# A change to a kernel

A Trainium2 kernel in raw Bass. Each change is traced through the code before it is run; then its result is given, and at the end why.

## The inputs

From the reference program:

~~~python
D_MODEL = 1024
BATCH = 1
SEQ = 512
DEPTH = 2
DEC_BATCH = 8
DEC_SEQ = 8
PAST_LEN = 2048
PAGE_SIZE = 128
HEAD_DIM = 64
N_MIXERS = 4
H_A = D_MODEL // (N_MIXERS * HEAD_DIM)
H_B = D_MODEL // (N_MIXERS * HEAD_DIM)
H_C = D_MODEL // (N_MIXERS * HEAD_DIM)
H_D = D_MODEL // (N_MIXERS * HEAD_DIM)
MIX_WIDTH = (H_A + H_B + H_C + H_D) * HEAD_DIM
DK_B = HEAD_DIM // 2
GLA_RANK = 16
GLA_TAU = 16.0
CHUNK = 64
Q_BLOCK = 128
ROPE_THETA = 500000.0
ROPE_DIMS = HEAD_DIM // 4
DILATIONS = ((128, 1), (512, 4), (2048, 16))
MAX_WINDOW = 2048
SB_BIAS_INIT = -6.0
D_FF = 2 * D_MODEL
EPS = 1e-6
PROJ_SIZES = (
    H_A * HEAD_DIM, H_A * HEAD_DIM, H_A * HEAD_DIM, H_A, H_A, H_A * HEAD_DIM,
    H_B * DK_B, H_B * DK_B, H_B * HEAD_DIM, H_B * HEAD_DIM, GLA_RANK,
    H_C * HEAD_DIM, H_C * HEAD_DIM, H_C * HEAD_DIM,
    H_D * HEAD_DIM, H_D * HEAD_DIM, H_D * HEAD_DIM,
)
N_IN = sum(PROJ_SIZES)
kernel_name = "hybrid_mlstm_gla_dilated_stickbreak_decoder_step"
~~~

The reference program's inputs, by name, type and shape:

~~~text
x_prompt: float32 [1, 512, 1024]
x_sample: float32 [8, 8, 1024]
cache_sb_k: float32 [2, 160, 128, 4, 64]
cache_sb_v: float32 [2, 160, 128, 4, 64]
page_table: int32 [8, 16]
cache_win_k: float32 [2, 8, 2048, 4, 64]
cache_win_v: float32 [2, 8, 2048, 4, 64]
state_mlstm_c: float32 [2, 8, 4, 64, 64]
state_mlstm_n: float32 [2, 8, 4, 64]
state_mlstm_m: float32 [2, 8, 4]
state_gla_s: float32 [2, 8, 4, 32, 64]
g_ffn1_pre: float32 [2, 1024]
w_ffn1_in: float32 [2, 1024, 4096]
w_ffn1_out: float32 [2, 2048, 1024]
g_ffn1_post: float32 [2, 1024]
g_mix_pre: float32 [2, 1024]
w_in: float32 [2, 1024, 3352]
b_ig: float32 [2, 4]
b_fg: float32 [2, 4]
g_head_a: float32 [2, 256]
w_gla_a2: float32 [2, 16, 128]
b_gla_a: float32 [2, 128]
g_head_b: float32 [2, 256]
b_sb: float32 [2, 4]
w_out: float32 [2, 1024, 1024]
g_mix_post: float32 [2, 1024]
g_ffn2_pre: float32 [2, 1024]
w_ffn2_in: float32 [2, 1024, 4096]
w_ffn2_out: float32 [2, 2048, 1024]
g_ffn2_post: float32 [2, 1024]
~~~

## The kernel

This version passes the check below. Parts that the changes do not touch are left out, as marked.

~~~python
from contextlib import ExitStack, contextmanager
import numpy as np
import concourse.bass as bass
from concourse import mybir
ALU = mybir.AluOpType
ACT = mybir.ActivationFunctionType
AX = mybir.AxisListType
F32 = mybir.dt.float32
I32 = mybir.dt.int32
F32R = mybir.dt.float32r
D_MODEL = 1024
SEQ = 512
DEPTH = 2
DEC_BATCH = 8
DEC_SEQ = 8
PAST_LEN = 2048
PAGE = 128
N_PAGES = PAST_LEN // PAGE
N_POOL = DEC_BATCH * N_PAGES * 5 // 4
# ... lines 20 to 31 left out
P = 128
# ... lines 33 to 37 left out
TILES = PT_TILES + 1
# ... lines 39 to 45 left out
NEAR = DILATIONS[1][0]
FAR_TILES = (PAST_LEN - NEAR) // (2 * P)
WIN_TILES = FAR_TILES + NEAR // P
UT = 4
SG = 4
GROUPS = DEC_BATCH // SG
# ... lines 52 to 54 left out
def constants():
    f = np.float32
    c = {}
    c["ident"] = np.eye(P, dtype=f)
    p = np.arange(P)
    u = np.arange(SEQ)
    def log_count(delta):
# ... lines 62 to 67 stand in the diff
    s = np.arange(NS)
    same = s[:, None] // DEC_SEQ == s[None, :] // DEC_SEQ
    ok = same & (s[None, :] >= s[:, None])
    c["s_turned_mask"] = np.where(ok, 0, NEG).astype(f)
    c["s_gla_mask"] = ok.astype(f)
    rs, rh, rq = p // (H * DEC_SEQ), p // DEC_SEQ % H, p % DEC_SEQ
    row = np.zeros((P, WIN_TILES * P), f)
    for t in range(WIN_TILES):
        if t < FAR_TILES:
            pos = t * 2 * P + p // 8 * 16 + p % 8
        else:
            pos = PAST_LEN - NEAR + (t - FAR_TILES) * P + p
        row[:, t * P:(t + 1) * P] = log_count(PAST_LEN + rq[:, None] - pos[None, :])
    c["s_win_mask"] = row
    g = np.arange(GROUPS)
    mine = (g[:, None, None] * SG + rs[None, :, None]) == (s // DEC_SEQ)[None, None, :]
# ... lines 84 to 96 left out
    c["keep_b"] = np.repeat(np.where(start, 0, 1)[None], P, 0).astype(f)
    q = np.arange(DEC_BATCH // 2)
    req = 2 * q[None, :] + (p // HD)[:, None]
    c["pair_tokens"] = (req[:, :, None] == (s // DEC_SEQ)[None, None, :]).astype(f)
    c["pair_last"] = ((req.T[None] * DEC_SEQ + DEC_SEQ - 1) == s[:, None, None]).astype(f)
    c["token_request"] = ((s // DEC_SEQ)[:, None] == np.arange(DEC_BATCH)[None, :]).astype(f)
    c["request_tokens"] = np.repeat(c["token_request"].T[None], P, 0).copy()
    c["gla_head"] = ((p // DK_B)[:, None] == np.arange(H)[None, :]).astype(f)
    c["gla_cols"] = np.repeat(c["gla_head"], HD, axis=1)
    inv = np.float32(THETA) ** (-np.arange(ROPE_HALF, dtype=f) / np.float32(ROPE_HALF))
    pos = np.concatenate([np.arange(SEQ), PAST_LEN + np.arange(NS) % DEC_SEQ, np.zeros(P - NS)]).astype(f)
    ang = (pos[:, None] * inv[None, :].astype(f)).astype(f)
    for name, fn in (("cos", np.cos), ("sin", np.sin)):
        c[name] = fn(ang).astype(f).reshape(TILES, P, ROPE_HALF).transpose(1, 0, 2).copy()
# ... lines 111 to 119 stand in the diff
        with st2:
            block = st2.enter_context(nc.Block())
            yield S, sb, block
        nums = sorted(s.num for s in S.values())
        while nums:
            run = 1
            while run < len(nums) and nums[run] == nums[0] + run:
                run += 1
            nc.all_engine_barrier(sems_to_clear=range(nums[0], nums[0] + run))
            nums = nums[run:]
# ... lines 130 to 145 left out
WEIGHT_SEMS = "raw_loaded0 raw_loaded1 w_hi w_lo chunk_done "
def weight_buffers(sb, raw=None):
    return dict(raw=raw if raw is not None else sb("w_raw", [P, 2, SLOT]),
                hi=sb("w_hi", [P, 2, SLOT], F32R), lo=sb("w_lo", [P, 2, SLOT], F32R))
# ... lines 150 to 162 left out
PRE_SEMS = "pre_gain_loaded rms_done inv_done normed turned h_hi h_lo "
def pre_buffers(sb, work):
    return dict(gain=sb("gain", [P, D_MODEL]), rms=sb("pre_rms", [P, TILES]), inv=sb("pre_inv", [P, TILES]),
                normed=work.rearrange("p (s n) -> p s n", s=2),
                hi=sb("h_hi", [P, KC, NT], F32R), lo=sb("h_lo", [P, KC, NT], F32R))
# ... lines 168 to 181 left out
def pre_vector(dve, E, S, W, B):
# ... lines 183 to 186 left out
    for t in range(TILES + 1):
        if t < TILES:
# ... lines 189 to 191 left out
            dve.scalar_tensor_tensor(B["normed"][:r, t % 2, :], E["x"][:r, t, :], B["inv"][:r, t:t + 1],
                                     B["gain"][:r, :], ALU.mult, ALU.mult).then_inc(S["normed"], 1)
# ... lines 194 to 213 left out
POST_SEMS = "post_gain_loaded half_done y_squares y_gained y_base y_rms y_inv added x_squares "
# ... lines 215 to 253 left out
    return dict(squares=sb("y_squares", [P, 2, TILES]), base=sb("y_base", [P, TILES]), rms=sb("y_rms", [P, TILES]),
                inv=sb("y_inv", [P, TILES]))
# ... lines 256 to 282 left out
def post_vector(dve, E, S, W, Y, y, gain, nk, base):
    for h in range(2):
# ... lines 285 to 288 left out
        for t, r in enumerate(ROWS):
            dve.wait_ge(S["y_squares"], TILES * h + t + 1)
            dve.tensor_tensor(y[:r, h, t * 512:(t + 1) * 512], E["ps"][:r, t, 0:512], gain[:r, h * 512:(h + 1) * 512],
                              ALU.mult).then_inc(S["y_gained"], 1)
            if h == 1:
# ... lines 294 to 298 left out
                dve.scalar_tensor_tensor(xt, y[:r, :, t * 512:(t + 1) * 512], Y["inv"][:r, t:t + 1], xt,
                                         ALU.mult, ALU.add).then_inc(S["added"], 1)
# ... lines 301 to 308 left out
def ffn(nc, E, l, name, g_pre, w_in, w_out, g_post):
    sems = PRE_SEMS + POST_SEMS + WEIGHT_SEMS + "unit_done silu_done a_done a_hi a_lo"
    WORK = 3 * D_MODEL
    with stage(nc, name, sems) as (S, sb, block):
# ... lines 313 to 325 left out
        def _(sp):
            sp.dma_start(B["gain"][:], layer_row(g_pre, l)).then_inc(S["pre_gain_loaded"], 16)
            def load(slot, n):
                dst = W["raw"][:, slot].rearrange("p (b c f) -> p b c f", b=2, c=KC)
                for b in range(2):
                    sp.dma_start(dst[:, b], w_v[:, b, :, bass.ds(n * P, P)]).then_inc(raw_sem(S, slot), 16)
            load(0, 0)
            load(1, 1)
            with sp.Fori(1, FF // 2) as i:
                for slot in range(2):
                    weight_room(sp, S, 2 * i + slot)
                    load(slot, 2 * i + slot)
            sp.wait_ge(S["normed"], TILES)
            sp.dma_start(B["gain"][:], layer_row(g_post, l)).then_inc(S["post_gain_loaded"], 16)
            post_sync(sp, S, W, w_out, l, FF, FF)
# ... lines 341 to 368 left out
        def _(act):
            pre_scalar(act, E, S, B, lambda n: split_scalar(act, S, W, n, n, 0, False))
            def two_chunks(i, first):
                for slot in range(2):
                    for half in range(2):
                        k = 2 * slot + half
                        if half == 0:
                            act.wait_ge(S["unit_done"], 2 * i + slot + 1)
                        else:
                            act.wait_ge(S["chunk_done"], 2 * i + slot + 1)
                        if not first:
                            act.wait_ge(S["a_lo"], 4 * i + k - 3)
                        act.activation(gate[:, k, :], E["ps"][:, 2 * k, 0:HALF], ACT.Silu).then_inc(S["silu_done"], 1)
                        act.wait_ge(S["a_done"], 4 * i + k + 1)
                        act.activation(a_part(a_hi, i, k), gate[:, k, :], ACT.Copy).then_inc(S["a_hi"], 1)
                    split_scalar(act, S, W, slot, 2 * i + slot + 2, i + 1, True)
            two_chunks(0, True)
            with act.Fori(1, FF // 2) as i:
                two_chunks(i, False)
            post_scalar(act, E, S, W, Y, y_scratch, x_scratch, FF, FF)
        @block.vector
        def _(dve):
            pre_vector(dve, E, S, W, B)
            with dve.Fori(0, FF // 2) as i:
                for slot in range(2):
                    for half in range(2):
                        k = 2 * slot + half
                        dve.wait_ge(S["silu_done"], 4 * i + k + 1)
                        dve.tensor_tensor(gate[:, k, :], gate[:, k, :], E["ps"][:, 2 * k + 1, 0:HALF],
                                          ALU.mult).then_inc(S["a_done"], 1)
                        dve.wait_ge(S["a_hi"], 4 * i + k + 1)
                        dve.tensor_tensor(a_part(a_lo, i, k), gate[:, k, :], a_part(a_hi, i, k).bitcast(F32),
                                          ALU.subtract).then_inc(S["a_lo"], 1)
                    split_vector(dve, S, W, slot, 2 * i + slot + 2)
            post_vector(dve, E, S, W, Y, y, B["gain"], FF, FF)
BLOCKS = (
# ... lines 405 to 417 left out
def project(nc, E, M, l, g_pre, w_in, O):
    sems = PRE_SEMS + WEIGHT_SEMS + "unit_done act_out dve_out ones_set"
    KH = KC // 2
    GATE_COL = W4
    with stage(nc, "pr", sems) as (S, sb, block):
# ... lines 423 to 425 left out
        units = []
# ... lines 427 to 436 left out
        chunks = 2 * len(BLOCKS)
        @block.sync
        def _(sp):
            sp.dma_start(B["gain"][:], layer_row(g_pre, l)).then_inc(S["pre_gain_loaded"], 16)
            for b, (kind, parts) in enumerate(BLOCKS):
                for hc in range(2):
# ... lines 443 to 447 left out
                    if b == 1:
                        (at, src, width), = parts
                        sp.dma_start(dst[:, :, at:at + width], w_v[:, cs, src:src + width]).then_inc(raw_sem(S, hc), 16)
                        for row, part, width in ((GATE_I, "ai", H), (GATE_F, "af", H), (LOWRANK, "blr", RANK)):
                            at = GATE_COL + row
                            sp.dma_start(dst[:, :, at:at + width], w_v[:, cs, COL[part]:COL[part] + width]).then_inc(
                                raw_sem(S, hc), 16)
                    else:
# ... lines 456 to 458 left out
                        for at, src, width in parts:
                            sp.dma_start(dst[:, :, at:at + width], w_v[:, cs, src:src + width]).then_inc(
# ... lines 461 to 516 left out
        def _(act):
            def split(n):
                act.wait_ge(raw_sem(S, n), raw_count(n))
                act.activation(W["hi"][:, n], W["raw"][:, n], ACT.Copy).then_inc(S["w_hi"], 1)
            pre_scalar(act, E, S, B, split)
            for n in range(2, chunks + 2):
                if n < chunks:
                    act.wait_ge(raw_sem(S, n % 2), raw_count(n))
                    act.wait_ge(S["chunk_done"], n - 1)
                    act.activation(W["hi"][:, n % 2], W["raw"][:, n % 2], ACT.Copy).then_inc(S["w_hi"], 1)
                if n % 2 == 1:
                    for u in numbers[(n - 2) // 2]:
                        if u % 2 == 0:
                            unit_wait(act, u)
                            for out, src, scale in copies(u):
                                ins = act.activation(out, src, ACT.Copy, scale=scale)
                            ins.then_inc(S["act_out"], 1)
        @block.vector
        def _(dve):
            dve.memset(M["VA"][:, :, :, HD:HD + 1], 1.0).then_inc(S["ones_set"], 1)
            pre_vector(dve, E, S, W, B)
            for n in range(2, chunks + 2):
                if n < chunks:
                    split_vector(dve, S, W, n % 2, n)
                if n % 2 == 1:
                    for u in numbers[(n - 2) // 2]:
                        if u % 2 == 1:
                            unit_wait(dve, u)
                            for out, src, scale in copies(u):
                                if scale == 1.0:
                                    ins = dve.tensor_copy(out, src)
                                else:
                                    ins = dve.tensor_scalar(out, src, scale, None, ALU.mult)
                            ins.then_inc(S["dve_out"], 1)
HEAD_SEMS = "squared ssq_done root_done root_inv_done head_scaled head_gated head_turned head_out "
def head_vector(dve, S, B, h, gate):
    n = len(PARTS)
    for rs, ts in PARTS:
        dve.tensor_tensor(B["sq"][rs, ts], h[rs, ts], h[rs, ts], ALU.mult).then_inc(S["squared"], 1)
    dve.wait_ge(S["squared"], n)
    for rs, ts in PARTS:
        dve.tensor_reduce(B["ssq"][rs, ts, :], B["sq"][rs, ts].rearrange("p t (h d) -> p t h d", h=H), AX.X,
                          ALU.add).then_inc(S["ssq_done"], 1)
# ... lines 560 to 563 left out
    for rs, ts in PARTS:
        hv = h[rs, ts].rearrange("p t (h d) -> p t h d", h=H)
        dve.tensor_tensor(hv, hv, B["ssq"][rs, ts, :].unsqueeze(3).to_broadcast(list(hv.shape)),
                          ALU.mult).then_inc(S["head_scaled"], 1)
    dve.wait_ge(S["head_scaled"], n)
    for rs, ts in PARTS:
        dve.tensor_tensor(h[rs, ts], h[rs, ts], gate[rs, ts], ALU.mult).then_inc(S["head_gated"], 1)
# ... lines 571 to 578 left out
        for pair in range(2):
# ... lines 580 to 586 left out
        for pair in range(2):
# ... lines 588 to 591 left out
    return dict(sq=sb("sq", [P, TILES, W4]), ssq=sb("ssq", [P, TILES, H]))
def mlstm(nc, E, M, l, I, O, C):
    sems = HEAD_SEMS + ("consts state bias gains dve_step act_step pe_step dve_to_act act_to_dve dve_to_pe "
# ... lines 595 to 598 left out
    with stage(nc, "ml", sems) as (S, sb, block):
# ... lines 600 to 688 left out
        units = [(h, c) for h in range(H) for c in range(TILES)]
# ... lines 690 to 891 left out
def gla(nc, E, M, l, I, O, C):
    NCH = SEQ // CHUNK
    sems = HEAD_SEMS + ("consts params states cleared dve_step low_ready pre_done pre_out y_ready act_to_dve "
# ... lines 895 to 897 left out
    with stage(nc, "gl", sems) as (S, sb, block):
# ... lines 899 to 931 left out
        def chunks(x):
# ... lines 933 to 935 left out
        def _(sp):
            for dst, n in ((keep, "keep_b"), (mask, "gla_mask"), (s_mask, "s_gla_mask"), (head, "gla_head"),
                           (head_cols, "gla_cols"), (req_tok, "request_tokens"), (tok_req, "token_request")):
                sp.dma_start(dst[:], C[n]).then_inc(S["consts"], 16)
            sp.dma_start(w2[:], I["w_gla_a2"][bass.ds(l, 1)].rearrange("o r n -> (o r) n")).then_inc(S["params"], 16)
            sp.dma_start(bias[:], layer_col(I["b_gla_a"], l)).then_inc(S["params"], 16)
            sp.dma_start(gain[:], layer_row(I["g_head_b"], l)).then_inc(S["params"], 16)
            sp.wait_ge(S["cleared"], 2)
            for h in range(H):
                sp.dma_start(s_state[h * DK_B:(h + 1) * DK_B, :, h * HD:(h + 1) * HD],
                             I["state_gla_s"][bass.ds(l, 1), :, h].rearrange("o r d e -> d (o r) e")).then_inc(S["states"], 16)
            n = 0
            sp.wait_ge(S["state_new"], NCH)
            for h in range(H):
                sp.dma_start(O["p_gla_s"][bass.ds(l, 1), 0, h].rearrange("o d e -> (o d) e"),
                             state[h * DK_B:(h + 1) * DK_B, NCH, h * HD:(h + 1) * HD]).then_inc(S["stored"], 16)
            sp.wait_ge(S["s_state_new"], DEC_BATCH)
            for h in range(H):
                sp.dma_start(O["s_gla_s"][bass.ds(l, 1), :, h].rearrange("o r d e -> d (o r) e"),
                             s_state[h * DK_B:(h + 1) * DK_B, :, h * HD:(h + 1) * HD]).then_inc(S["stored"], 16)
            sp.wait_ge(S["stored"], 16 * 2 * H)
        @block.vector
        def _(dve):
            step = stepper(dve, S["dve_step"])
            dve.memset(state[:, 0, :], 0.0).then_inc(S["cleared"], 1)
            dve.memset(s_state[:], 0.0).then_inc(S["cleared"], 1)
# ... lines 962 to 965 left out
            for half in range(2):
                dve.tensor_scalar(y[:, half * HALF:(half + 1) * HALF], ps[:, half, 0:HALF], bias[:, 0:1], None,
                                  ALU.add).then_inc(S["y_ready"], 1)
# ... lines 969 to 980 left out
            for n, (dst, x, e) in enumerate(((qi, BQ, y), (qq, BQ, e1), (kk, BK, mid), (kd, BK, rest))):
                dve.wait_ge(S["exps_done"], n + 1)
                dve.tensor_tensor(dst[:], M["TR"][:, x, :], e[:], ALU.mult).then_inc(S["factors_ready"], 1)
# ... lines 984 to 986 left out
            def spread_query(t):
# ... lines 988 to 990 left out
                dve.tensor_tensor(qh[:, t % 2, :, 0:r], qq[:, tok(t)].unsqueeze(1).to_broadcast([P, H, r]),
                                  head[:].unsqueeze(2).to_broadcast([P, H, r]), ALU.mult).then_inc(S["query_ready"], 1)
            spread_query(0)
            for t, r in enumerate(ROWS):
# ... lines 995 to 1000 left out
                dve.tensor_tensor(att[:r, t % 2, :, 0:r], ps[:r, t % 2, 0:H * r].rearrange("p (h t) -> p h t", h=H),
                                  mk.unsqueeze(1).to_broadcast([r, H, r]), ALU.mult).then_inc(S["att_ready"], 1)
                dve.wait_ge(S["keys_turned"], t + 1)
                dve.tensor_copy(kdt[:r, t, :], ps[:r, 2 + t % 2, 0:P]).then_inc(S["keys_ready"], 1)
                if t < PT_TILES:
                    for j in range(2):
# ... lines 1007 to 1009 left out
                        dve.scalar_tensor_tensor(state[:, c + 1, :], state[:, c, :], whole[:, c:c + 1], upd[:],
                                                 ALU.mult, ALU.add).then_inc(S["state_new"], 1)
                        dve.wait_ge(S["state_new"], c + 1)
            dve.tensor_tensor(s_qi[:], qi[:, SEQ:NT].unsqueeze(1).to_broadcast([P, DEC_BATCH, NS]), req_tok[:],
                              ALU.mult).then_inc(S["s_query_ready"], 1)
            dve.wait_ge(S["keys_ready"], TILES)
            dve.tensor_tensor(s_kd[:], kdt[:NS, PT_TILES, :].unsqueeze(1).to_broadcast([NS, DEC_BATCH, P]),
                              tok_req[:].unsqueeze(2).to_broadcast([NS, DEC_BATCH, P]), ALU.mult).then_inc(S["s_keys_ready"], 1)
            dve.wait_ge(S["out_done"], TILES)
            for s in range(DEC_BATCH):
                dve.wait_ge(S["s_update_done"], s + 1)
                step(dve.tensor_tensor(upd[:], ps[:, 4 + s % 2, 0:W4], head_cols[:], ALU.mult))
                dve.scalar_tensor_tensor(s_state[:, s, :], s_state[:, s, :], whole[:, NCH + s:NCH + s + 1], upd[:],
                                         ALU.mult, ALU.add).then_inc(S["s_state_new"], 1)
# ... lines 1024 to 1055 left out
        def _(pe):
# ... lines 1057 to 1073 left out
            for t, r in enumerate(ROWS):
# ... lines 1075 to 1090 left out
                if t < PT_TILES:
                    for j in range(2):
# ... lines 1093 to 1095 left out
                        else:
                            pe.wait_ge(S["cleared"], 1)
# ... lines 1098 to 1114 left out
def rotary(nc, E, M, l, O, C):
    with stage(nc, "ro", "consts dve_step turned_q turned_k act_out dve_out rotated") as (S, sb, block):
# ... lines 1117 to 1120 left out
        def _(sp):
            sp.dma_start(cos[:], C["cos"]).then_inc(S["consts"], 16)
            sp.dma_start(sin[:], C["sin"]).then_inc(S["consts"], 16)
        @block.vector
        def _(dve):
# ... lines 1126 to 1143 left out
            for n in range(2 * TILES):
                t, pair = n // 2, n % 2
                dve.wait_ge(S["turned_k"], n + 1)
                dve.tensor_copy(M["CKT"][:, pair, tok(t)], E["ps"][:, 2 + n % 2, 0:ROWS[t]]).then_inc(S["dve_out"], 1)
        @block.scalar
        def _(act):
            for n in range(2 * TILES):
                t, pair = n // 2, n % 2
                act.wait_ge(S["turned_q"], n + 1)
                act.activation(M["CQT"][:, pair, tok(t)], E["ps"][:, n % 2, 0:ROWS[t]], ACT.Copy,
                               scale=QK_SCALE).then_inc(S["act_out"], 1)
        @block.tensor
        def _(pe):
            pe.wait_ge(S["rotated"], 4)
            for n in range(2 * TILES):
                t, pair = n // 2, n % 2
                r = ROWS[t]
                if n >= 2:
                    pe.wait_ge(S["act_out"], n - 1)
                    pe.wait_ge(S["dve_out"], 3 * TILES + n - 1)
                pe.transpose(E["ps"][:, n % 2, 0:r], M["CQK"][:r, t, pair * P:(pair + 1) * P],
                             E["ident"][:r, :r]).then_inc(S["turned_q"], 1)
                pe.transpose(E["ps"][:, 2 + n % 2, 0:r], M["CQK"][:r, t, W4 + pair * P:W4 + (pair + 1) * P],
                             E["ident"][:r, :r]).then_inc(S["turned_k"], 1)
def prompt_attention(nc, E, M, l, kind, qT, kT, v, chunk, I, O, C):
    sems = ("consts scores_done z_ready maxima negated sums_done inverse act_step dve_step scanned a_ready "
            "turned pt_act pt_dve out_done out_copied stored")
    window = kind == "window"
    with stage(nc, "pw" if window else "pd", sems) as (S, sb, block):
# ... lines 1173 to 1183 left out
        def _(sp):
            sp.dma_start(mask[:], C["win_mask" if window else "strict_mask"]).then_inc(S["consts"], 16)
            if not window:
                sp.dma_start(bias[:], layer_row(I["b_sb"], l)).then_inc(S["consts"], 16)
            if window:
                n = 0
                for src, pn, sn in ((M["DKV"][:, :, 0:W4], "p_sb_k", "s_sb_k"), (M["DKV"][:, :, W4:], "p_sb_v", "s_sb_v"),
                                    (M["CV"][:], "p_win_v", "s_win_v"), (M["CQK"][:, :, W4:], "p_win_k", "s_win_k")):
                    po = O[pn][bass.ds(l, 1)].rearrange("o b (t p) h d -> p (o b t) (h d)", p=P)
                    so = O[sn][bass.ds(l, 1)].rearrange("o b t h d -> (o b t) (h d)")
                    sp.dma_start(po, src[:, 0:PT_TILES, :]).then_inc(S["stored"], 16)
                    sp.dma_start(so, src[:NS, PT_TILES, :]).then_inc(S["stored"], 16)
                    n += 2
                sp.wait_ge(S["stored"], 16 * n)
# ... lines 1198 to 1230 left out
        def _(dve):
# ... lines 1232 to 1234 left out
            for i in range(PT_TILES):
# ... lines 1236 to 1239 left out
                if window:
                    dve.tensor_tensor(z[:, :, 0:w], ps[:, 0:H, 0:w],
                                      mask[:, SEQ - w:SEQ].unsqueeze(1).to_broadcast([P, H, w]), ALU.add).then_inc(S["z_ready"], 1)
                    dve.wait_ge(S["z_ready"], i + 1)
                    step(dve.tensor_reduce(mx[:], z[:, :, 0:w], AX.X, ALU.max))
                    dve.tensor_scalar(mx[:], mx[:], -1.0, None, ALU.mult).then_inc(S["negated"], 1)
                    dve.wait_ge(S["sums_done"], H * (i + 1))
                    step(dve.reciprocal(total[:], total[:]))
                    dve.tensor_tensor(z[:, :, 0:w], z[:, :, 0:w], total[:].unsqueeze(2).to_broadcast([P, H, w]),
                                      ALU.mult).then_inc(S["a_ready"], 1)
                else:
                    dve.tensor_tensor(z[:, :, 0:w], ps[:, 0:H, 0:w], bias[:, 0:H].unsqueeze(2).to_broadcast([P, H, w]),
                                      ALU.add).then_inc(S["z_ready"], 1)
                    dve.wait_ge(S["z_ready"], i + 1)
                    dve.tensor_tensor(z[:, :, w - P:w], z[:, :, w - P:w], mask[:].unsqueeze(1).to_broadcast([P, H, P]),
                                      ALU.add).then_inc(S["maxima"], 1)
# ... lines 1256 to 1269 left out
        def _(act):
            act.preload_act_table_set("natural_log_exp_and_others")
            for i in range(PT_TILES):
# ... lines 1273 to 1293 left out
                for pair in range(2):
                    act.wait_ge(S["out_done"], H * i + 2 * pair + 2)
                    act.activation(M["mixT"][:, chunk + pair, i * P:(i + 1) * P], ps[:, 6 + pair, 0:P],
                                   ACT.Copy).then_inc(S["out_copied"], 1)
SLOTS = 4
# ... lines 1299 to 1303 left out
def side_plan():
    passes, units, chunks = [], [], []
    nth = {"stick": 0, "window": 0}
    for p, (kind, g) in enumerate(SIDE_ORDER):
        window = kind == "window"
# ... lines 1309 to 1324 left out
        passes.append(dict(kind=kind, window=window, g=g, unit0=unit0, end=end, chunk0=first, chunks=len(groups),
                           row=nth["window"] if window else None))
# ... lines 1327 to 1373 left out
    return dict(passes=passes, units=units, chunks=chunks, turn_at=turn_at, value_at=value_at, ends=ends, ticks=ticks,
                events=events, scored=scored, valued=valued)
def sample_attention(nc, E, M, l, I, C):
    ps = E["ps"]
    DQT, DKT = M["TR"][:, DQ:DQ + 2, :], M["TR"][:, DK:DK + 2, :]
    G = side_plan()
    passes, units, chunks = G["passes"], G["units"], G["chunks"]
    U, NP_ = len(units), len(G["passes"])
    ev_a, ev_b = G["events"]["a"], G["events"]["b"]
    ROW = WIN_TILES * P + NS
    def chunk_scored(c):
        return G["scored"]["new", c["m"]] if c["new"] else G["scored"]["unit", c["unit0"] + len(c["tiles"]) - 1]
    def chunk_valued(c):
        return G["valued"]["new", c["m"]] if c["new"] else G["valued"]["unit", c["unit0"] + len(c["tiles"]) - 1]
    def weighed_at(t, lag):
        return [c for c in chunks if not c["window"] and c["tick"] + lag == t]
    def rows_at(t, lag):
        return [q for q in passes if q["window"] and chunks[q["chunk0"] + q["chunks"] - 1]["tick"] + lag == t]
# ... lines 1392 to 1399 stand in the diff
        zs = sb("zs", [P, Z_SLOTS, UT * P])
        f = sb("f", [P, Z_SLOTS, UT * P])
        zw = sb("zw", [P, GROUPS, ROW])
        one = sb("one", [P, 1])
        win_mask = sb("win_mask", [P, WIN_TILES * P])
        pT = sb("pT", [P, 2, UT * P])
        new_mask = sb("new_mask", [P, 2, GROUPS, NS])
        head_cols = sb("head_cols", [P, W4])
        gather = sb("gather", [P, SG * DEC_SEQ])
# ... lines 1409 to 1423 left out
        def load_unit(sp, values, n):
            m, i, t = units[n]
            c = chunks[m]
            buf, sem = (vn, vsem[n % SLOTS]) if values else (kn, ksem[n % SLOTS])
            slot = buf[:, n % SLOTS]
            if c["window"]:
                cache = I["cache_win_v"] if values else I["cache_win_k"]
                rows_ = cache[bass.ds(l, 1), SG * c["g"]:SG * c["g"] + SG].rearrange("o j r n d -> (o j) r (n d)")
                if t < FAR_TILES:
                    src = rows_[:, t * 2 * P:(t + 1) * 2 * P, :].rearrange("j (a b) x -> j a b x", b=16)
                    for j in range(SG):
                        sp.dma_start(slot[:, j], src[j, :, 0:8]).then_inc(sem, 16)
                else:
                    r0 = PAST_LEN - NEAR + (t - FAR_TILES) * P
                    sp.dma_start(slot, rows_[:, r0:r0 + P, :].rearrange("j p x -> p j x")).then_inc(sem, 16)
            else:
                cache = I["cache_sb_v"] if values else I["cache_sb_k"]
                at = (c["g"] * N_PAGES + t) * SG
                _, pages = nc.values_load_multi_w_load_instructions(
                    E["pages"][0:1, at:at + SG], engines=(sp.engine,), min_val=0, max_val=DEPTH * N_POOL - 1,
                    skip_runtime_bounds_check_because="the page table numbers pages of the pool")
# ... lines 1445 to 1453 stand in the diff
                             (gather[:], "gather_rows"), (pair_head[:], "pair_head"), (bias_rows[:], "bias_rows"),
                             (win_mask[:], "s_win_mask")):
                sp.dma_start(dst, C[src]).then_inc(S["consts"], 16)
# ... lines 1457 to 1467 stand in the diff
                    if n is not None and n + SLOTS < U:
# ... lines 1469 to 1481 stand in the diff
                        pe.wait_ge(S["free_" + name], e - len(banks) + 1)
                    for j in range(SG):
                        mm = pe.transpose(ps[:, banks[e % len(banks)], j * P:(j + 1) * P],
                                          kn[:, n % SLOTS, j, pair * P:(pair + 1) * P], E["ident"][:])
                    mm.then_inc(S["turned_" + name], 1)
            def score_room(m):
                if m >= len(SCORE_BANKS):
                    pe.wait_ge(S["z_ready"], m - len(SCORE_BANKS) + 1)
            def score_unit(n):
                m, i, t = units[n]
                p = chunks[m]["p"]
                pe.wait_ge(S["free_a"], ev_a["k", n] + 1)
                pe.wait_ge(S["free_b"], ev_b["k", n] + 1)
                if i == 0:
                    score_room(m)
                for pair in range(2):
# ... lines 1498 to 1504 stand in the diff
                m = c["m"]
                kT = M["CKT"] if c["window"] else DKT
                score_room(m)
                for pair in range(2):
                    for j in range(SG):
                        mm = pe.matmul(ps[32 * j:32 * j + 32, SCORE_BANKS[m % len(SCORE_BANKS)], 0:NS],
                                       qb[:, c["p"], pair, j].rearrange("p h q -> p (h q)"), kT[:, pair, SEQ:NT],
                                       start=(pair == 0), stop=(pair == 1), tile_position=(0, 32 * j),
                                       skip_group_check=True)
                mm.then_inc(S["scores_done"], 1)
            def turn_weights(c):
                name, events, banks = ("a", ev_a, TURN_A) if c["m"] % 2 == 0 else ("b", ev_b, TURN_B)
                e = events["p", c["m"]]
                if c["window"]:
                    pe.wait_ge(S["row_ready"], passes[c["p"]]["row"] + 1)
# ... lines 1520 to 1529 left out
            def value_unit(m, n):
                c = chunks[m]
                name, events = ("a", ev_a) if m % 2 == 0 else ("b", ev_b)
                pe.wait_ge(S["free_" + name], events["p", m] + 1)
                first = c["first"] and (n is None or n == c["unit0"])
                if first and c["p"] > 0:
                    pe.wait_ge(S["rows_ready"], c["p"])
                if n is None:
                    v_new = M["CV"][:NS, PT_TILES, :] if c["window"] else M["DKV"][:NS, PT_TILES, W4:]
                    mm = pe.matmul(ps[:, OUT_BANK, 0:W4], pT[:NS, m % 2, 0:P], v_new, start=first, stop=c["last"],
# ... lines 1540 to 1546 stand in the diff
                                       start=first, stop=c["last"] and i == len(c["tiles"]) - 1, skip_group_check=True,
                                       tile_position=(0, 32 * j))
                mm.then_inc(S["out_units"], 1)
            def gather_rows(p):
                pe.wait_ge(S["rows_ready"], p + 1)
                if p >= 1:
                    pe.wait_ge(S["out_copied"], p)
                for pair in range(2):
                    mm = pe.matmul(ps[:, GATHER_BANK, pair * 32:pair * 32 + 32], rows[:, pair * P:(pair + 1) * P],
# ... lines 1556 to 1577 left out
        def _(act):
            act.preload_act_table_set("natural_log_exp_and_others")
            def copy_keys(n):
# ... lines 1581 to 1584 left out
                act.activation(kt[:, n % 2, 0], ps[:, TURN_A[e % len(TURN_A)], :], ACT.Copy).then_inc(S["free_a"], 1)
            def copy_weights(c):
# ... lines 1587 to 1589 left out
                if m >= 2:
                    act.wait_ge(S["out_units"], chunk_valued(chunks[m - 2]))
                act.activation(pT[:r, m % 2, 0:w], ps[:r, TURN_A[e % len(TURN_A)], 0:w], ACT.Copy).then_inc(S["free_a"], 1)
            for t in range(G["ticks"]):
                if t < U:
                    copy_keys(t)
                for q in rows_at(t, 1):
                    act.wait_ge(S["negated"], q["row"] + 1)
# ... lines 1598 to 1615 left out
                if t - 1 in G["ends"]:
                    p = G["ends"][t - 1]
                    q = passes[p]
                    chunk, at = (4 if q["window"] else 6), SEQ + SG * DEC_SEQ * q["g"]
# ... lines 1620 to 1624 left out
        def _(dve):
# ... lines 1626 to 1629 left out
            for p, q in enumerate(passes):
                qT = M["CQT"] if q["window"] else DQT
                for pair in range(2):
                    qv = qT[:, pair, SEQ + 32 * q["g"]:SEQ + 32 * q["g"] + 32].rearrange("p (s q) -> p s q", q=DEC_SEQ)
                    dve.tensor_tensor(qb[:, p, pair], qv.unsqueeze(2).to_broadcast([P, SG, H, DEC_SEQ]),
                                      pair_head[:, pair, :].unsqueeze(1).unsqueeze(3).to_broadcast([P, SG, H, DEC_SEQ]),
                                      ALU.mult).then_inc(S["q_ready"], 1)
            dve.wait_ge(S["bias_ready"], 1)
            dve.wait_ge(S["ones_ready"], 1)
            def copy_keys(n):
                e = ev_b["k", n]
                dve.wait_ge(S["turned_b"], e + 1)
                if n >= 2:
                    dve.wait_ge(S["scores_done"], G["scored"]["unit", n - 2])
                dve.tensor_copy(kt[:, n % 2, 1], ps[:, TURN_B[e % len(TURN_B)], :]).then_inc(S["free_b"], 1)
            def copy_weights(c):
                m, e = c["m"], ev_b["p", c["m"]]
                r, w = (P, c["width"]) if not c["new"] else (NS, P)
                dve.wait_ge(S["turned_b"], e + 1)
                if m >= 2:
                    dve.wait_ge(S["out_units"], chunk_valued(chunks[m - 2]))
                dve.tensor_copy(pT[:r, m % 2, 0:w], ps[:r, TURN_B[e % len(TURN_B)], 0:w]).then_inc(S["free_b"], 1)
            def take(c):
# ... lines 1653 to 1659 left out
                else:
                    if c["stick"] >= Z_SLOTS:
                        before = next(x for x in chunks if x["stick"] == c["stick"] - Z_SLOTS)["m"]
                        dve.wait_ge(S["turned_a" if before % 2 == 0 else "turned_b"],
# ... lines 1664 to 1669 left out
            for t in range(G["ticks"]):
                if t < U:
                    copy_keys(t)
                for c in weighed_at(t, 1):
                    s, w = c["stick"], c["width"]
                    dve.wait_ge(S["ln_done"], s + 1)
                    dve.scalar_tensor_tensor(f_of(c), z_of(c), 0.0, f_of(c), ALU.max, ALU.add).then_inc(S["f_done"], 1)
                    dve.wait_ge(S["f_done"], s + 1)
                    carried = 0.0 if c["first"] else f[:, (s - 1) % Z_SLOTS, 0:1]
                    dve.tensor_tensor_scan(f_of(c)[:, ::-1], one[:, 0:1].to_broadcast([P, w]), f_of(c)[:, ::-1], carried,
                                           ALU.mult, ALU.add).then_inc(S["sum_done"], 1)
# ... lines 1681 to 1685 left out
                for q in rows_at(t, 0):
                    dve.wait_ge(S["z_ready"], q["chunk0"] + q["chunks"])
                    dve.tensor_reduce(mx[:, q["g"]:q["g"] + 1], zw[:, q["g"]], AX.X, ALU.max).then_inc(S["maxed"], 1)
                    dve.wait_ge(S["maxed"], q["row"] + 1)
                    dve.tensor_scalar(mx[:, q["g"]:q["g"] + 1], mx[:, q["g"]:q["g"] + 1], -1.0, None,
                                      ALU.mult).then_inc(S["negated"], 1)
# ... lines 1692 to 1694 left out
                if t in G["ends"]:
                    p = G["ends"][t]
                    q = passes[p]
                    if q["window"]:
                        dve.wait_ge(S["row_ready"], q["row"] + 1)
                        dve.reciprocal(total[:, q["g"]:q["g"] + 1], total[:, q["g"]:q["g"] + 1]).then_inc(S["inv_done"], 1)
                        dve.wait_ge(S["inv_done"], q["row"] + 1)
                    dve.wait_ge(S["out_units"], chunk_valued(chunks[q["chunk0"] + q["chunks"] - 1]))
                    if p >= 1:
                        dve.wait_ge(S["gathered"], p)
                    if q["window"]:
                        dve.scalar_tensor_tensor(rows[:], ps[:, OUT_BANK, 0:W4], total[:, q["g"]:q["g"] + 1], head_cols[:],
                                                 ALU.mult, ALU.mult).then_inc(S["rows_ready"], 1)
# ... lines 1708 to 1714 stand in the diff
        hi = sb("mix_hi", [P, KC, NT], F32R)
        lo = sb("mix_lo", [P, KC, NT], F32R)
        gain = sb("gain", [P, D_MODEL])
        Y = post_buffers(sb)
        Y["scale"], Y["eps"] = 1.0 / D_MODEL, EPS
        turned = M["TR"][:].rearrange("p m n -> p (m n)")
        y = turned[:, 0:2 * TILES * 512].rearrange("p (h n) -> p h n", h=2)
# ... lines 1722 to 1724 left out
        def _(sp):
            sp.dma_start(gain[:], layer_row(I["g_mix_post"], l)).then_inc(S["post_gain_loaded"], 16)
            post_sync(sp, S, W, I["w_out"], l, KC, 0)
        @block.tensor
        def _(pe):
            pe.wait_ge(S["mix_lo"], KC)
            post_tensor(pe, E, S, W, hi, lo, KC, 0)
        @block.scalar
        def _(act):
            split_scalar(act, S, W, 0, 0, 0, False)
            split_scalar(act, S, W, 1, 1, 0, False)
            for c in range(KC):
                act.activation(hi[:, c], M["mixT"][:, c], ACT.Copy).then_inc(S["mix_hi"], 1)
            post_scalar(act, E, S, W, Y, y_scratch, x_scratch, KC, 0)
        @block.vector
        def _(dve):
            split_vector(dve, S, W, 0, 0)
            split_vector(dve, S, W, 1, 1)
            for c in range(KC):
                dve.wait_ge(S["mix_hi"], c + 1)
                dve.tensor_tensor(lo[:, c], M["mixT"][:, c], hi[:, c].bitcast(F32), ALU.subtract).then_inc(S["mix_lo"], 1)
            post_vector(dve, E, S, W, Y, y, gain, KC, 0)
def mixing(nc, E, l, I, O, C):
    with ExitStack() as ctx:
        def sb(n, shape, dt=F32):
            return ctx.enter_context(nc.sbuf_tensor(n, shape, dt))
# ... lines 1751 to 1758 left out
        mlstm(nc, E, M, l, I, O, C)
        gla(nc, E, M, l, I, O, C)
        rotary(nc, E, M, l, O, C)
        DQT, DKT = M["TR"][:, DQ:DQ + 2, :], M["TR"][:, DK:DK + 2, :]
        prompt_attention(nc, E, M, l, "window", M["CQT"], M["CKT"], M["CV"], 4, I, O, C)
        prompt_attention(nc, E, M, l, "stick", DQT, DKT, M["DKV"][:, :, W4:], 6, I, O, C)
        sample_attention(nc, E, M, l, I, C)
        output(nc, E, M, l, I)
def program(nc, I, O, C):
    with ExitStack() as ctx:
        def sb(n, shape, dt=F32):
            return ctx.enter_context(nc.sbuf_tensor(n, shape, dt))
        E = dict(
# ... lines 1772 to 1780 stand in the diff
                sp.dma_start(E["x"][:NS, PT_TILES, :], I["x_sample"].rearrange("b t n -> (b t) n")).then_inc(S["loaded"], 16)
                sp.dma_start(E["ident"][:], C["ident"]).then_inc(S["loaded"], 16)
                for g in range(GROUPS):
# ... lines 1784 to 1794 stand in the diff
                act.wait_ge(S["cleared"], 1)
                for t, r in enumerate(ROWS):
                    if t > 0:
                        act.wait_ge(S["squares_done"], t)
                    act.activation(scratch[:r], E["x"][:r, t, :], ACT.Square,
                                   accum_out=E["sumsq"][:r, t:t + 1]).then_inc(S["squares_done"], 1)
        with nc.Fori(0, DEPTH) as l:
            ffn(nc, E, l, "f1", I["g_ffn1_pre"], I["w_ffn1_in"], I["w_ffn1_out"], I["g_ffn1_post"])
            mixing(nc, E, l, I, O, C)
            ffn(nc, E, l, "f2", I["g_ffn2_pre"], I["w_ffn2_in"], I["w_ffn2_out"], I["g_ffn2_post"])
        with stage(nc, "end", "stored") as (S, _sb, block):
            @block.sync
            def _(sp):
                sp.dma_start(O["y_prompt"].rearrange("b (t p) n -> p (b t) n", p=P), E["x"][:, 0:PT_TILES, :]).then_inc(S["stored"], 16)
                sp.dma_start(O["y_sample"].rearrange("b t n -> (b t) n"), E["x"][:NS, PT_TILES, :]).then_inc(S["stored"], 16)
                sp.wait_ge(S["stored"], 32)
# ... lines 1811 to 1826 left out
def kernel(**inputs):
# ... lines 1828 to 1830 left out
    arrays, I, O, C = {}, {}, {}, {}
    for name in INPUTS:
        a = np.ascontiguousarray(inputs[name])
        arrays[f"in_{name}"] = a
        I[name] = nc.dram_tensor(f"in_{name}", a.shape, mybir.dt.from_np(a.dtype), kind="ExternalInput").ap()
    for name, a in constants().items():
        arrays[f"const_{name}"] = a
        C[name] = nc.dram_tensor(f"const_{name}", a.shape, F32, kind="ExternalInput").ap()
    for name, shape in OUTPUTS.items():
        O[name] = nc.dram_tensor(f"out_{name}", shape, F32, kind="ExternalOutput").ap()
# ... lines 1841 to 1843 left out
~~~

## The check

Each version is built for the chip and then run in the instruction-level simulator with its race detector on. The run must end, and the outputs must be finite and agree with the reference within bounds. A version can fail by a data race, a semaphore race, a deadlock, NaN or inf, wrong values, a read of memory that it has not written, or a refusal by the build. The simulator fills memory that was never written with NaN and refuses most reads of bytes that still belong to an earlier tile. The race detector takes semaphore waits and drains, with what follows from them, as order. Queue order serves between TensorE's matmuls and transposes, except in the row-tile case below; on another engine it does not order a compute instruction's write after an earlier compute instruction's read, whatever the distance. It also counts as data races, when nothing orders them, two engines on one PSUM bank and 32-partition quadrant, reads included; two matmuls from different row tiles of one tiling mode into one bank and quadrant; and two Pool instructions in which different Q7 cores both read or both write the same 16 partitions, the cores being counted from each operand's start partition. A wait on an engine's compute instruction covers its earlier compute instructions. Most reads of SBUF or PSUM bytes last written under another tensor's name are refused, padding included.

## Change 1, to the kernel above

~~~diff
--- before.py
+++ after.py
@@ -62,6 +62,7 @@
         n = sum(((delta >= 0) & (delta <= w) & (delta % d == 0)).astype(np.int64) for w, d in DILATIONS)
         return np.where(n > 0, np.log(np.maximum(n, 1)), NEG).astype(f)
     c["win_mask"] = log_count(p[:, None] + (SEQ - P) - u[None, :])
+    c["lane"] = (p % (P // SG))[:, None].astype(f)
     c["strict_mask"] = np.where(p[:, None] > p[None, :], 0, NEG).astype(f)
     c["turned_mask"] = np.where(p[None, :] >= p[:, None], 0, NEG).astype(f)
     c["gla_mask"] = ((p[None, :] >= p[:, None]) & (p[None, :] // CHUNK == p[:, None] // CHUNK)).astype(f)
@@ -111,9 +112,9 @@
     return c
 RESIDENT = ("ident",)
 @contextmanager
-def stage(nc, name, sems):
+def stage(nc, name, sems, kept=None):
     with ExitStack() as st:
-        S = dict(**{s: st.enter_context(nc.semaphore(f"{name}_{s}")) for s in sems.split()})
+        S = dict(**{s: st.enter_context(nc.semaphore(f"{name}_{s}")) for s in sems.split()}, **(kept or {}))
         st2 = ExitStack()
         def sb(n, shape, dt=F32):
             return st.enter_context(nc.sbuf_tensor(f"{name}_{n}", shape, dt))
@@ -1392,8 +1393,9 @@
     sems = ("consts bias_loaded k0 k1 k2 k3 v0 v1 v2 v3 q_ready bias_turned bias_ready turned_a turned_b free_a free_b "
             "scores_done z_ready maxed negated abs_done exp_done ln_done f_done sum_done scanned a_ready row_ready inv_done "
             "out_units rows_ready gathered out_copied ones_ready pages_moved")
-    with stage(nc, "sa", sems) as (S, sb, block):
+    with stage(nc, "sa", sems, E["page_sems"]) as (S, sb, block):
         ksem, vsem = (S["k0"], S["k1"], S["k2"], S["k3"]), (S["v0"], S["v1"], S["v2"], S["v3"])
+        pagesem = (S["page0"], S["page1"], S["page2"], S["page3"])
         kn = sb("kn", [P, SLOTS, SG, W4])
         vn = sb("vn", [P, SLOTS, SG, W4])
         kt = sb("kt", [P, 2, 2, SG * P])
@@ -1445,9 +1447,27 @@
                 for j, page in enumerate(pages):
                     src = cache.rearrange("l q n h d -> (l q) n (h d)")[bass.ds(page, 1)].rearrange("o n x -> (o n) x")
                     sp.dma_start(slot[:, j], src).then_inc(sem, 16)
-        def landed(n):
-            near = [chunks[units[x][0]]["window"] and units[x][2] >= FAR_TILES for x in range(n % SLOTS, n + 1, SLOTS)]
-            return 16 * sum(1 if x else SG for x in near)
+        def gather_pages(pool, n):
+            m, i, t = units[n]
+            cache = I["cache_sb_k"].rearrange("l q (r i) h d -> (l q r) (i h d)", i=SG)
+            at = chunks[m]["g"] * N_PAGES + t
+            pool.indirect_dma_start(kn[:, n % SLOTS].rearrange("p i x -> p (i x)"), None, cache,
+                                    bass.IndirectOffsetOnAxis(ap=E["page_rows"][:, at:at + 1], axis=0)
+                                    ).then_inc(pagesem[n % SLOTS], 16)
+        def keys_of(n, pair, j):
+            if chunks[units[n][0]]["window"]:
+                return kt[:, n % 2, pair, j * P:(j + 1) * P]
+            return kt[:, n % 2, pair].rearrange("d (i j p) -> d j p i", i=SG, j=SG)[:, j]
+        def landed(values, n):
+            mine = [units[x][2] >= FAR_TILES for x in range(n % SLOTS, n + 1, SLOTS)
+                    if chunks[units[x][0]]["window"]]
+            pages = sum(not chunks[units[x][0]]["window"] for x in range(n % SLOTS, n + 1, SLOTS))
+            return 16 * (sum(1 if near else SG for near in mine) + (SG * pages if values else 0))
+        def keys_landed(pe, n):
+            if chunks[units[n][0]]["window"]:
+                pe.wait_ge(ksem[n % SLOTS], landed(False, n))
+            else:
+                pe.wait_ge(pagesem[n % SLOTS], 16 * (n // SLOTS + 1))
         @block.sync
         def _(sp):
             for dst, src in ((new_mask[:, 0], "s_win_new"), (new_mask[:, 1], "s_sb_new"), (head_cols[:], "head_cols"),
@@ -1457,11 +1477,9 @@
             sp.dma_start(b[:], layer_col(I["b_sb"], l)).then_inc(S["bias_loaded"], 16)
             nc.disable_value_cache = True
             for n in range(SLOTS):
-                load_unit(sp, False, n)
-            for n in range(SLOTS):
                 load_unit(sp, True, n)
             for t in range(G["ticks"]):
-                if t + SLOTS < U:
+                if t + SLOTS < U and chunks[units[t + SLOTS][0]]["window"]:
                     sp.wait_ge(S["turned_b"], ev_b["k", t] + 1)
                     load_unit(sp, False, t + SLOTS)
                 for m, n in G["value_at"].get(t, ()):
@@ -1469,13 +1487,23 @@
                         sp.wait_ge(S["out_units"], G["valued"]["unit", n])
                         load_unit(sp, True, n + SLOTS)
             nc.disable_value_cache = False
+        @block.gpsimd
+        def _(pool):
+            for n in range(U):
+                if not chunks[units[n][0]]["window"]:
+                    if n >= SLOTS:
+                        pool.wait_ge(S["turned_b"], ev_b["k", n - SLOTS] + 1)
+                    gather_pages(pool, n)
+            for x in range(SLOTS):
+                pool.wait_ge(pagesem[x], 16 * (GROUPS * N_PAGES // SLOTS))
+            pool.dma_reset(range(pagesem[0].num, pagesem[0].num + SLOTS))
         @block.tensor
         def _(pe):
             pe.wait_ge(S["consts"], 16 * 7)
             pe.wait_ge(S["bias_loaded"], 16)
             pe.matmul(ps[:, GATHER_BANK, 64:65], bias_rows[:], b[:], start=True, stop=True).then_inc(S["bias_turned"], 1)
             def turn_keys(n):
-                pe.wait_ge(ksem[n % SLOTS], landed(n))
+                keys_landed(pe, n)
                 for pair, (name, events, banks) in enumerate((("a", ev_a, TURN_A), ("b", ev_b, TURN_B))):
                     e = events["k", n]
                     if e >= len(banks):
@@ -1498,7 +1526,7 @@
                     for j in range(SG):
                         mm = pe.matmul(ps[32 * j:32 * j + 32, SCORE_BANKS[m % len(SCORE_BANKS)], i * P:(i + 1) * P],
                                        qb[:, p, pair, j].rearrange("p h q -> p (h q)"),
-                                       kt[:, n % 2, pair, j * P:(j + 1) * P], start=(pair == 0), stop=(pair == 1),
+                                       keys_of(n, pair, j), start=(pair == 0), stop=(pair == 1),
                                        tile_position=(0, 32 * j), skip_group_check=True)
                 mm.then_inc(S["scores_done"], 1)
             def score_new(c):
@@ -1540,7 +1568,7 @@
                                    skip_group_check=True)
                 else:
                     i = n - c["unit0"]
-                    pe.wait_ge(vsem[n % SLOTS], landed(n))
+                    pe.wait_ge(vsem[n % SLOTS], landed(True, n))
                     for j in range(SG):
                         mm = pe.matmul(ps[32 * j:32 * j + 32, OUT_BANK, 0:W4],
                                        pT[:, m % 2, i * P + 32 * j:i * P + 32 * j + 32], vn[:, n % SLOTS, j, :],
@@ -1708,7 +1736,8 @@
                     else:
                         dve.tensor_tensor(rows[:], ps[:, OUT_BANK, 0:W4], head_cols[:], ALU.mult).then_inc(S["rows_ready"], 1)
             dve.tensor_scalar(E["pages"][:], E["pages"][:], N_POOL, None, ALU.add).then_inc(S["pages_moved"], 1)
-            dve.wait_ge(S["pages_moved"], 1)
+            dve.tensor_scalar(E["page_rows"][:], E["page_rows"][:], N_POOL * PAGE // SG, None, ALU.add).then_inc(S["pages_moved"], 1)
+            dve.wait_ge(S["pages_moved"], 2)
 def output(nc, E, M, l, I):
     with stage(nc, "ou", POST_SEMS + WEIGHT_SEMS + "mix_hi mix_lo") as (S, sb, block):
         W = weight_buffers(sb)
@@ -1772,9 +1801,13 @@
             x=sb("x", [P, TILES, D_MODEL]),
             ident=sb("ident", [P, P]), sumsq=sb("sumsq", [P, TILES]), eps=sb("eps", [P, 1]),
             pages=sb("pages", [1, DEC_BATCH * N_PAGES], I32),
+            page_rows=sb("page_rows", [P, GROUPS * N_PAGES], I32),
             ps=ctx.enter_context(nc.psum_tensor("ps", [P, 8, 512], F32)))
-        with stage(nc, "start", "loaded cleared squares_done") as (S, stage_sb, block):
+        E["page_sems"] = {f"page{x}": ctx.enter_context(nc.semaphore(f"page{x}")) for x in range(SLOTS)}
+        with stage(nc, "start", "loaded cleared squares_done rows_loaded widened") as (S, stage_sb, block):
             scratch = stage_sb("scratch", [P, D_MODEL])
+            lane = stage_sb("lane", [P, 1])
+            wide = stage_sb("wide", [P, GROUPS * N_PAGES])
             @block.sync
             def _(sp):
                 sp.dma_start(E["x"][:, 0:PT_TILES, :], I["x_prompt"].rearrange("b (t p) n -> p (b t) n", p=P)).then_inc(S["loaded"], 16)
@@ -1784,11 +1817,22 @@
                     for j in range(SG):
                         at = E["pages"][0:1, g * SG * N_PAGES:(g + 1) * SG * N_PAGES].rearrange("o (t j) -> o t j", j=SG)
                         sp.dma_start(at[:, :, j], I["page_table"][SG * g + j:SG * g + j + 1, :], allow_slow_non_contiguous=True).then_inc(S["loaded"], 16)
+                for g in range(GROUPS):
+                    for j in range(SG):
+                        row = I["page_table"][SG * g + j:SG * g + j + 1, :].rearrange("o n -> (o n)")
+                        sp.dma_start(E["page_rows"][32 * j:32 * j + 32, g * N_PAGES:(g + 1) * N_PAGES],
+                                     row.partition_broadcast(32)).then_inc(S["rows_loaded"], 16)
+                sp.dma_start(lane[:], C["lane"]).then_inc(S["rows_loaded"], 16)
                 sp.wait_ge(S["loaded"], 48 + 16 * DEC_BATCH)
+                sp.wait_ge(S["rows_loaded"], 16 * DEC_BATCH + 16)
             @block.vector
             def _(dve):
                 dve.memset(E["sumsq"][:], 0.0).then_inc(S["cleared"], 1)
                 dve.memset(E["eps"][:], EPS)
+                dve.wait_ge(S["rows_loaded"], 16 * DEC_BATCH + 16)
+                dve.tensor_copy(wide[:], E["page_rows"][:]).then_inc(S["widened"], 1)
+                dve.wait_ge(S["widened"], 1)
+                dve.tensor_scalar(E["page_rows"][:], wide[:], PAGE // SG, lane[:, 0:1], ALU.mult, ALU.add)
             @block.scalar
             def _(act):
                 act.wait_ge(S["loaded"], 48 + 16 * DEC_BATCH)
~~~

### Trace

1. Hunks in order.
 - `constants` gains `lane`, [128,1] fp32, p % 32.
 - `stage` accepts `kept` semaphores. They enter `S`, so the closing clear covers them.
 - `sample_attention` passes `E["page_sems"]` and defines `pagesem`.
 - `gather_pages`, `keys_of`, `landed(values, n)` and `keys_landed` are new.
 - Sync drops its first four key loads, and later loads keys only for window units.
 - A Pool block gathers the stick keys into `kn`, then waits and calls `dma_reset`.
 - PE waits through `keys_landed`, its score matmul reads `keys_of`, and its value wait uses `landed(True, n)`.
 - DVE advances `page_rows` next to `pages`, with the count raised to 2.
 - The program adds resident `page_rows` [128,32] int32 and four semaphores. Its start stage adds `lane`, `wide`, `rows_loaded` and `widened`.

2. Row numbers. For g=0, j=0 the DMA fills partitions 0..31, columns 0..15, with the 16 page numbers of request 0. For g=1, j=3 it fills partitions 96..127, columns 16..31, from request 7. Eight DMAs and the lane load give 16*8+16 = 144, the value DVE waits for. `tensor_copy(wide, page_rows)` increments `widened`, and its wait stands before `page_rows` is overwritten, so write after read is closed. The result is page*32 + lane. With `N_POOL` = 8*16*5//4 = 160 it stays below 5120 in layer 0, exact in fp32. All 128 partitions and 32 columns are written.

3. Does the last start instruction, which has no increment, reach Pool in time? The Pool reader lies in a much later stage. The stage exit runs `nc.all_engine_barrier` after its Block, so that write is followed by barriers before any gather.

4. Gather addressing. The source view is "(l q r) (i h d)" with i=4, so rows hold 4*4*64 = 1024 floats and there are 2*160*32 = 10240 rows. The destination `kn[:, slot]` flattens to [128, 1024]. Partition 32j+r receives tokens 4r..4r+3 of request j's page. `at = g*16 + t` matches the column layout. The offset is one int32 per partition. Layer 1 adds 160*128//4 = 5120, exactly the rows of one layer, so the largest index is 10239. No bound is crossed. The Trainium skill's DMA page assigns indirect DMAs to GPSIMD, which is the issuer here.

5. Is the token order restored? PE transposes `kn[:, slot, i, pair]` to columns i*128 + (32j+r). `keys_of` splits 512 as (i=4, j=4, p=32), permutes to [d, j, p, i] and takes j: column 4p+i reads kt at i*128+32j+p. That is token 4p+i of request j. The score columns thus keep token order 0..127, as the separately loaded values need. Strides are 1 and 128 within the free dimension; partitions remain dim 0. The rhs now has free shape (32,4) against an output of 128 columns: equal counts, with two free dimensions. Legal for an operand with several element steps. Whether the builder wants identical ranks is not printed.

6. Key counts. For stick n=0 PE waits for `page0` >= 16; n=5 waits for `page1` >= 32; n=31 waits for `page3` >= 128. This is exact if stick units are numbers 0..31. Pool's final wait is 16*(32//4) = 128, the total per slot. Suspicion: a window pass placed first would have its initial keys unloaded, and one placed between would make `n//SLOTS+1` too high, causing a hang. `SIDE_ORDER` is left out, so this cannot be decided. The formulas and the dropped initial loads both fit stick-first.

7. Window keys under stick-first. Sync's first key load is unit 32, issued at t=28 after `turned_b` covers unit 28. `landed(False, 32)` counts only window members of slot 0: a far tile gives 16*4 = 64 and a near one 16. Later trips accumulate in the same way. Values: `landed(True, n)` adds 4 per stick unit, the former sum. Value loads are untouched, including the four initial ones.

8. Slot reuse. Pool gathers n=4 only after `turned_b` covers unit 0. The b transposes follow the a transposes on PE and matmuls complete in program order, so both reads of slot 0 are finished. At unit 32 Sync's wait serves the same purpose, and PE had waited for gather 28 before turning it. Two gathers in flight never share a semaphore: n+4 is issued after PE consumed n. That also meets the DMA page's warning about intermediate counts, since each multiple of 16 is complete. No cycle appears: Pool waits on PE four units behind.

9. Does DVE's `page_rows` update race the gathers' offset reads? DVE's `copy_keys` waits for `turned_b` of every unit, and PE turned each stick unit after its `pagesem` count. Every gather has finished before DVE's last instruction. The write follows by chain. The two final updates touch different tensors, and the wait for 2 covers both.

10. Ending the page semaphores. Pool waits for all four at 128, then resets DMA state over four numbers starting at `pagesem[0].num`. The four are entered in succession before any stage semaphore, so they should be adjacent. PE's waits for 128 at n=28..31 are not ordered before this reset. Is that a clear racing a wait? If `dma_reset` zeroed the counts, PE could hang or race. The code clears those same numbers separately in `stage` by `sems_to_clear`, which would be redundant if the reset did so. This suggests that the reset touches generator state only. The Trainium skill does not say what it does. After the barrier clear, layer 1 starts from zero, so the count formula repeats.

11. Space: 128 bytes per partition resident, and in the start stage 4 + 128 more. Growth is small. Semaphores rise by four permanent ones and two in start.

12. Weighing. Data layout, counts, reuse and layer advance close. The riskiest new access is the Pool gather into `kn`, closed by `pool.wait_ge(S["turned_b"], ev_b["k", n - SLOTS] + 1)` and PE's `pagesem` wait. Residual risks are the reset beside PE's last page waits, the unseen pass order and the matmul's rank. None is shown by printed lines to fail, so a pass is the forecast.

Verdict before the run: it passes the check (chance of passing: 66 in 100).

### Result

The version passed the check. It also gave the right result on a Trainium2 chip.

## Why change 1 passed

A near version failed with a semaphore race:

~~~text
SemaphoreRace: Pool (I-9521) drains, which waits for semaphore $100 page0 to reach 256, the software DGE's count for the DMAs it queued on it, but the semaphore is at 128 after being decremented or cleared without a dma_reset: on hardware Pool is still waiting (dma_reset the semaphore before clearing it).
~~~

From that version to this one:

~~~diff
--- before.py
+++ after.py
@@ -1495,4 +1495,7 @@
                         pool.wait_ge(S["turned_b"], ev_b["k", n - SLOTS] + 1)
                     gather_pages(pool, n)
+            for x in range(SLOTS):
+                pool.wait_ge(pagesem[x], 16 * (GROUPS * N_PAGES // SLOTS))
+            pool.dma_reset(range(pagesem[0].num, pagesem[0].num + SLOTS))
         @block.tensor
         def _(pe):
~~~

The easiest place to break is the reuse of the four page semaphores over `nc.Fori(0, DEPTH)`. They are software-DGE semaphores: each `indirect_dma_start` on Pool adds 16. The 32 stick gathers put 8 on each, so 128 per layer. `stage` puts the kept semaphores into `S`, and its closing `sems_to_clear` clears them, so PE's waits `16 * (n // SLOTS + 1)` can start again in the second layer.

The message states the deciding rule: the software DGE keeps its own count of what it queued on a semaphore. A clear without `dma_reset` leaves that count standing, and Pool's drain waits for it. The near version lacks the reset. Its count had reached 256, two layers of 128, while `page0` stood at 128, so Pool would still be waiting on hardware.

Here Pool first waits for 128 on each semaphore, so its gathers have landed. It then runs `pool.dma_reset(range(pagesem[0].num, pagesem[0].num + SLOTS))` before the stage's clear. The added lines are the only difference between the versions. The message ties the fault to the missing reset. The reset without the four waits is not run.

The trace in hindsight. The forecast was right. Step 10 came nearest to the cause: it placed `dma_reset` before the separate `sems_to_clear` and inferred that the reset "touches generator state only". That fits the message's order, reset before clear, but was a guess from redundancy. The trace never showed that omitting the reset would leave a count of 256 against 128, and step 12 named the gather into `kn` as the riskiest access instead. Step 6 rested on the left-out `SIDE_ORDER`; the pass fits stick units coming first. Step 5 left open a right operand with two free dimensions, and the build accepted it. Step 10's doubt about PE's last page waits beside the reset drew no report, and the chip result was right.

To carry over. When Pool-issued DMAs count on a semaphore that is cleared and reused in a loop, check that the DMAs are waited for and that a `dma_reset` of that semaphore precedes each clear.
